# A change to a kernel

A Trainium2 kernel in raw Bass. Each change is traced through the code before it is run; then its result is given, and at the end why.

## The inputs

From the reference program:

~~~python
D_MODEL = 1024
BATCH = 1
SEQ = 1024
DEPTH = 1
DEC_BATCH = 8
DEC_SEQ = 8
PAST_LEN = 4096
PAGE_SIZE = 128
N_Q_HEADS = 8
N_KV_HEADS = 2
HEAD_DIM = 64
GQA_GROUP = N_Q_HEADS // N_KV_HEADS
WINDOW = 128
ATTN_BLOCK = WINDOW
ROPE_THETA = 10000.0
N_RET_HEADS = 4
RET_KEY_DIM = 128
RET_VAL_DIM = 256
RET_CHUNK = 128
RET_THETA = 10000.0
D_FF = ((8 * D_MODEL // 3 + 127) // 128) * 128
DEEPNORM_ALPHA = (2.0 * DEPTH) ** 0.25
DEEPNORM_BETA = (8.0 * DEPTH) ** -0.25
LN_EPS = 1e-5
GN_EPS = 1e-6
NEG_INF = -1e30
Q_W = N_Q_HEADS * HEAD_DIM
KV_W = N_KV_HEADS * HEAD_DIM
RQ_W = N_RET_HEADS * RET_KEY_DIM
RV_W = N_RET_HEADS * RET_VAL_DIM
IN_SPLITS = (Q_W, KV_W, KV_W, RQ_W, RQ_W, RV_W, RV_W, D_MODEL, D_MODEL)
VALUE_GROUPS = (2, 5)
N_IN = sum(IN_SPLITS)
kernel_name = 'hybrid_swa_sink_retention_macaron_deepnorm_step'
_drawn_inputs = setup_inputs
def setup_inputs(seed: int = 0) -> dict:
    key = jax.random.key(seed)
    ks = jax.random.split(key, 16)
    f32 = jnp.float32
    W = min(WINDOW, PAST_LEN)
    x_prompt = jax.random.normal(ks[0], (BATCH, SEQ, D_MODEL), f32)
    x_sample = jax.random.normal(ks[1], (DEC_BATCH, DEC_SEQ, D_MODEL), f32)
    cache_k = jax.random.normal(ks[2], (DEPTH, DEC_BATCH, W, N_KV_HEADS, HEAD_DIM), f32)
    cache_v = jax.random.normal(ks[3], (DEPTH, DEC_BATCH, W, N_KV_HEADS, HEAD_DIM), f32) * DEEPNORM_BETA
    state_ret = jax.random.normal(ks[4], (DEPTH, DEC_BATCH, N_RET_HEADS, RET_KEY_DIM, RET_VAL_DIM), f32) * 0.5
    ln_g = 1.0 + 0.02 * jax.random.normal(ks[5], (DEPTH, 3, D_MODEL), f32)
    ln_b = 0.02 * jax.random.normal(ks[6], (DEPTH, 3, D_MODEL), f32)
    ffn_wi = jax.random.normal(ks[7], (DEPTH, 2, D_MODEL, 2 * D_FF), f32) * (D_MODEL ** -0.5)
    ffn_wo = jax.random.normal(ks[8], (DEPTH, 2, D_FF, D_MODEL), f32) * (D_FF ** -0.5) * DEEPNORM_BETA
    col_scale = jnp.concatenate([jnp.full((w,), DEEPNORM_BETA if gi in VALUE_GROUPS else 1.0, f32) for gi, w in enumerate(IN_SPLITS)])
    w_in = jax.random.normal(ks[9], (DEPTH, D_MODEL, N_IN), f32) * (D_MODEL ** -0.5) * col_scale
    attn_sinks = jax.random.normal(ks[10], (DEPTH, N_Q_HEADS), f32)
    w_br_attn = jax.random.normal(ks[11], (DEPTH, Q_W, D_MODEL), f32) * (Q_W ** -0.5)
    w_br_ret = jax.random.normal(ks[12], (DEPTH, RV_W, D_MODEL), f32) * (RV_W ** -0.5)
    w_o = jax.random.normal(ks[13], (DEPTH, D_MODEL, D_MODEL), f32) * (D_MODEL ** -0.5) * DEEPNORM_BETA
    return {'x_prompt': x_prompt, 'x_sample': x_sample, 'cache_k': cache_k, 'cache_v': cache_v,
            'state_ret': state_ret, 'ln_g': ln_g, 'ln_b': ln_b, 'ffn_wi': ffn_wi, 'ffn_wo': ffn_wo,
            'w_in': w_in, 'attn_sinks': attn_sinks, 'w_br_attn': w_br_attn, 'w_br_ret': w_br_ret, 'w_o': w_o}
def setup_inputs(seed=0):
    import zlib
    import numpy as np
    out = dict(_drawn_inputs(seed))
    spreads = {}
    factors = {}
    for name, (base, spread) in spreads.items():
        noise = np.random.default_rng([zlib.crc32(name.encode()), seed]).standard_normal(out[name].shape)
        drawn = base * np.exp(spread * noise) if base else spread * noise
        out[name] = __import__('jax').numpy.asarray(drawn.astype(out[name].dtype))
    for name, factor in factors.items():
        out[name] = (out[name] * factor).astype(out[name].dtype)
    return out
~~~

## The kernel

This version passes the check below. Parts that the changes do not touch are left out, as marked.

~~~python
from contextlib import ExitStack
import numpy as np
import concourse.bass as bass
from concourse import mybir
F32 = mybir.dt.float32
FR = mybir.dt.float32r
ACT = mybir.ActivationFunctionType
ALU = mybir.AluOpType
AXX = mybir.AxisListType.X
P = 128
D = 1024
KT = D // P
# ... lines 13 to 15 left out
SEQ, DB, DT = 1024, 8, 8
PAST = 4096
T = SEQ + DB * DT
NT = (T + P - 1) // P
SR = DB * DT
BANK = 512
HQ, HKV, HD = 8, 2, 64
GQ = HQ // HKV
HR, DK, DV = 4, 128, 256
WIN = 128
NG = 3
TG = 3 * P
# ... lines 28 to 31 left out
MSLOTS = 4
# ... lines 33 to 35 left out
OFF = {}
# ... lines 37 to 39 left out
    OFF[_n] = _o
# ... lines 41 to 49 left out
STEPS = PRODS * KD
# ... lines 51 to 60 left out
def tokens_of(G):
    return TG if G < NG - 1 else 2 * P + SR
# ... lines 63 to 68 left out
def build_timeline(G):
    last = G == NG - 1
    def su(h, half):
        return [("SU" + "ab"[half], h)] if last else []
    gates = [("GB", f) for f in range(KT)] + [("GA", f) for f in range(KT)]
    merge = []
    def gate():
        k, f = gates.pop(0)
        due = [("MB", merge.pop(0))] if merge else []
# ... lines 78 to 114 stand in the diff
    while gates:
        s += gate()
    s += [("MB", f) for f in merge]
    s += [("A", 0), ("A", 1), ("A", 2), ("WO", 0), ("A", 3)]
    if last:
        s += [("WO", 1), ("WO", 2), ("WO", 3)] + [("LNS", t) for t in range(3)] + [("LNH", t) for t in range(3)]
    else:
# ... lines 122 to 128 stand in the diff
        for kind, x in build_timeline(G):
            g = G + {"+": 1, "-": -1}.get(kind[-1], 0)
            out.append((kind.strip("+-"), g, x, n))
            n += STAGE_PIECES.get(kind, 0)
# ... lines 133 to 137 left out
def slot_of(n):
    return n % MSLOTS
# ... lines 140 to 143 left out
def piece_sources(w):
    def cols(src, off, width, k0, nk):
        return src.rearrange("(k p) n -> p k n", p=P)[:, k0:k0 + nk, off:off + width]
    out = [None] * NPIECES
    for G_, kind, x, n in [(G, k, x, n) for k, G, x, n in TIMELINE]:
        for i in range(STAGE_PIECES.get(kind, 0)):
            if kind == "P":
                out[n + i] = [(512, 0, cols(w["w_in"], OFF["qr"] + x * DK, DK, 2 * i, 2)),
                              (512, DK, cols(w["w_in"], OFF["kr"] + x * DK, DK, 2 * i, 2)),
# ... lines 153 to 160 stand in the diff
                out[n + i] = [(P, 0, cols(w["w_in"], OFF[kind.lower()] + x * P, P, 0, KT))]
            elif kind == "B":
                r = x * DV + i * P
                out[n + i] = [(D, 0, w["w_br_ret"][r:r + P, :].rearrange("p (k n) -> p k n", k=1))]
            elif kind == "A":
                out[n + i] = [(256, 0, cols(w["w_br_attn"], x * 256, 256, 0, 4))]
            elif kind == "WO":
# ... lines 168 to 170 left out
def raw_counts(sources):
    total, out = [0] * RAW, []
    for n in range(NPIECES):
        total[n % RAW] += 16 * (len(sources[n]) if sources[n] else 1)
        out.append(total[n % RAW])
    return out
def hybrid_layer(nc, w, c, o):
    sources = piece_sources(w)
    RAW_AT = raw_counts(sources)
    with ExitStack() as ctx:
        def sem(name):
            return ctx.enter_context(nc.semaphore(name))
        def sb(name, cols, dt=F32, stack=ctx):
            return stack.enter_context(nc.sbuf_tensor(name, [P, cols], dt))
        def at(name, off, cols, dt=F32):
            with ExitStack() as s:
                if off:
                    sb("below_" + name, off, F32, s)
                return sb(name, cols, dt, s)
# ... lines 190 to 192 left out
        def little(name, cols):
# ... lines 194 to 207 left out
        ps = ctx.enter_context(nc.psum_tensor("ps", [P, 8 * BANK], F32))
# ... lines 209 to 233 left out
        def stack(name, cols, dt=F32):
# ... lines 235 to 263 left out
        racc = stack("racc", KT * TG)
# ... lines 265 to 267 left out
        sig = stack("sig", KT * TG)
# ... lines 269 to 281 left out
        hi_ready, lo_ready = sem("hi_ready"), sem("lo_ready")
        piece_used = sem("piece_used")
# ... lines 284 to 323 left out
        m_ready, m_hi_ready, m_lo_ready = sem("m_ready"), sem("m_hi_ready"), sem("m_lo_ready")
# ... lines 325 to 328 left out
        def wslot(n, lo):
            s = slot_of(n)
            return (w_lo4 if lo else w_hi4)[:, s * D:(s + 1) * D]
# ... lines 332 to 338 left out
        def bank(b, rows=P, off=0, n=BANK):
            return ps[0:rows, b * BANK + off:b * BANK + off + n]
        def split_hi(eng, n):
            eng.wait_ge(raw_loaded[n % RAW], RAW_AT[n])
            if n >= MSLOTS:
                eng.wait_ge(piece_used, n - MSLOTS + 1)
            s = n % RAW
            nc.scalar.activation(wslot(n, False), raw[:, s * D:(s + 1) * D], ACT.Copy).then_inc(hi_ready, 1)
        def split_lo(eng, n):
            eng.wait_ge(hi_ready, n + 1)
            s = n % RAW
            nc.vector.tensor_tensor(wslot(n, True), raw[:, s * D:(s + 1) * D], fr(wslot(n, False)),
                                    ALU.subtract).then_inc(lo_ready, 1)
# ... lines 352 to 371 left out
        def part(t, k):
            return t[:, k * 512:(k + 1) * 512]
        def step_source(q, k, s):
            return (part(b11_t3, k), part(b21_t4, k), part(t2, k), part(t1, k), b_raw[s][:], part(b11_t3, k),
                    part(b21_t4, k))[q]
# ... lines 377 to 387 left out
        def sample_heads(dst):
            for par in range(2):
                pr = slice(par * HD, (par + 1) * HD)
                for nkv in range(HKV):
                    src = ps[pr, 2 * BANK + nkv * 256:2 * BANK + (nkv + 1) * 256]\
                        .rearrange("p (b h s t) -> p h s b t", b=DB, h=2, s=2)[:, :, par]
                    out = dst[pr, 2 * nkv * TG:(2 * nkv + 2) * TG].rearrange("p (h c) -> p h c", h=2)[:, :, 2 * P:2 * P + SR]
                    yield par, nkv, src, out.rearrange("p h (b t) -> p h b t", b=DB)
        class Pace:
            def __init__(self, eng, split, start):
                self.eng, self.split, self.n = eng, split, start
            def upto(self, n):
                while self.n < min(n, NPIECES):
                    self.split(self.eng, self.n)
                    self.n += 1
            def stage(self, first, count):
# ... lines 404 to 409 stand in the diff
            def load_x(t, f):
                if f == 0:
                    src = w["x_prompt"][0, t * P:(t + 1) * P, :] if t < NT - 1 else w["x_sample"].rearrange("b t d -> (b t) d")
                else:
# ... lines 414 to 424 left out
            def load_step(f, t):
# ... lines 426 to 439 left out
                if q == 0:
                    sp.dma_start(part(b11_t3, k), even[:, 0:512]).then_inc(d_loaded[s], 16)
                elif q == 1:
                    sp.dma_start(part(b21_t4, k), odd[:, 0:512]).then_inc(d_loaded[s], 16)
# ... lines 444 to 467 left out
            def load_piece(n):
                if n >= RAW:
                    sp.wait_ge(lo_ready, n - RAW + 1)
                s = n % RAW
                for width, off, src in sources[n]:
                    k, cols = src.shape[1], src.shape[2]
# ... lines 474 to 490 left out
            sp.wait_ge(m_ready, KT * NG)
# ... lines 492 to 501 left out
        def _(pool):
            step = [0]
            def link(ins):
                step[0] += 1
                ins.then_inc(pool_step, 1)
                pool.wait_ge(pool_step, step[0])
# ... lines 508 to 516 left out
            def rstd(idx, t):
# ... lines 518 to 521 left out
                nc.gpsimd.tensor_scalar(nmr[0:R, t:t + 1], mv[0:R, 2 * t:2 * t + 1], rs[0:R, t:t + 1], -1.0,
                                        ALU.mult, ALU.mult).then_inc(ln_rstd, 1)
            def affine(k, t):
# ... lines 525 to 532 left out
                nc.gpsimd.tensor_tensor(y_tile(t), y_tile(t), b_rows[0:R, :], ALU.add).then_inc(ln_affine, 1)
# ... lines 534 to 551 left out
            def combos(f, p):
                if p:
                    pool.wait_ge(xb_done, 28 * f + 7 * p)
                elif f:
                    pool.wait_ge(piece_used, NPIECES)
# ... lines 557 to 566 left out
                nc.gpsimd.tensor_tensor(part(tm, 0), b12, b11, sub).then_inc(xb_sum, 1)
                nc.gpsimd.tensor_tensor(part(tm, 1), b22, b12, sub).then_inc(xb_sum, 1)
                pool.wait_ge(xb_sum, v + 1)
                nc.gpsimd.tensor_tensor(part(tm, 2), b22, part(tm, 0), sub).then_inc(xb_sum, 1)
                pool.wait_ge(xb_sum, v + 3)
                nc.gpsimd.tensor_tensor(part(tm, 3), b21, part(tm, 2), sub).then_inc(xb_sum, 1)
            def ffn(f):
# ... lines 574 to 593 left out
                for t in (4, 5):
                    if f:
                        pool.wait_ge(scaled_last, t - 3)
                        nc.gpsimd.tensor_tensor(y_tile(t), y_tile(t), ln_bd[:], ALU.add).then_inc(ln_affine, 1)
# ... lines 598 to 600 left out
            for kind, G, x, n in TIMELINE:
# ... lines 602 to 606 left out
                elif kind == "P" and G == NG - 1 and x == 0:
                    pool.wait_ge(piece_used, n)
# ... lines 609 to 629 left out
                elif kind == "KVA" and G == NG - 1:
                    pool.wait_ge(piece_used, n)
# ... lines 632 to 653 left out
        def _(act):
            act.dma_start(ident[:], c["ident"]).then_inc(ident_loaded, 16)
            act.dma_start(fold[:], c["fold"]).then_inc(ident_loaded, 16)
            def xT_evac(v, t, dst, width, col):
                R = rows_of(t)
                act.wait_ge(xt_done, v + 1)
                pair = ps[:, xt_base(v) * BANK:][:, 0:KT * P].rearrange("p (k c) -> p k c", k=KT)[:, :, 0:R]
                out = dst[:].rearrange("p (k c) -> p k c", c=width)[:, :, col:col + R]
                nc.scalar.activation(out, pair, ACT.Copy).then_inc(xT_hi_ready, 1)
# ... lines 663 to 755 left out
            def ffn(f):
# ... lines 757 to 770 left out
                for t in range(3, STEPS):
# ... lines 772 to 778 left out
                    if f == 0 and t in (6 * KD + 6, 6 * KD + 8, 6 * KD + 10):
                        x = (t - 6 * KD - 6) // 2
                        xT_evac(x, x, xg_hi, TG, x * P)
            pace = Pace(act, split_hi, 0)
            ffn(0)
            pace.upto(MSLOTS + 1)
# ... lines 785 to 788 left out
            def link(ins):
                chain[0] += 1
                ins.then_inc(act_step, 1)
                act.wait_ge(act_step, chain[0])
            n_unit = [0]
            n_tile = [0]
            for kind, G, x, n in TIMELINE:
                g = HR * G + x
                TGn = tokens_of(G)
                k = STAGE_PIECES.get(kind, 0)
                if k:
                    pace.stage(n, k)
                if kind == "XT":
                    xT_evac(3 * G + x, 3 * G + x, xg_hi, TG, x * P)
                elif kind == "P":
# ... lines 804 to 806 left out
                        if G == NG - 1 and x >= 2:
                            act.wait_ge(su_done, 2 * (x - 1))
                    for t0, nt, R in parts_of(G):
                        src = ps[0:R, 0:3 * BANK].rearrange("p (t c) -> p t c", t=3)[:, t0:t0 + nt, 2 * DK:]
# ... lines 811 to 818 stand in the diff
                        src = ps[0:R, 3 * BANK:6 * BANK].rearrange("p (t c) -> p t c", t=3)[:, t0:t0 + nt, 0:DV]
                        dst = gs[0:R, (g % 2) * 3 * DV:(g % 2 + 1) * 3 * DV].rearrange("p (t c) -> p t c", t=3)[:, t0:t0 + nt, :]
                        ins = nc.scalar.activation(dst, src, ACT.Silu)
                    ins.then_inc(gs_ready, 1)
                elif kind == "TR":
# ... lines 824 to 826 left out
                    nc.scalar.activation(qT[:, 0:TGn], bank(0, n=TGn), ACT.Copy).then_inc(qkT_ready, 1)
                    nc.scalar.activation(kT[:, 0:TGn], bank(1, n=TGn), ACT.Copy).then_inc(qkT_ready, 1)
                elif kind == "PVQ":
# ... lines 830 to 832 left out
                    for i, (t0, nt, R) in enumerate(parts_of(G)):
                        ins = nc.scalar.activation(orow[0:R, t0 * DV:(t0 + nt) * DV],
                                                   ps[0:R, 6 * BANK + t0 * DV:6 * BANK + (t0 + nt) * DV], ACT.Copy,
                                                   scale=qdec_t[0:R, HR * i + x:HR * i + x + 1])
                    ins.then_inc(o_ready, 1)
                elif kind == "T":
                    act.wait_ge(t_done, g + 1)
                    b = 4 if x < HR - 1 else 6
                    src = ps[:, b * BANK:(b + 2) * BANK].rearrange("p (e c) -> p e c", e=2)[:, :, 0:TGn]
                    dst = orT_hi[:].rearrange("p (e c) -> p e c", e=2)[:, :, 0:TGn]
                    nc.scalar.activation(dst, src, ACT.Copy).then_inc(or_hi_ready, 1)
                elif kind in ("GB", "GA"):
                    act.wait_ge(piece_used, n + 1)
                    b = gate_bank(G, x + (KT if kind == "GA" else 0))
                    if kind == "GA":
# ... lines 848 to 850 left out
                    nc.scalar.activation(sig[:, x * TG:x * TG + TGn], bank(b, n=TGn), ACT.Sigmoid).then_inc(sig_done, 1)
# ... lines 852 to 864 left out
                elif kind == "TRK":
                    act.wait_ge(trk_done, G + 1)
                    link(nc.scalar.activation(kaT[:, 0:P], ka_prev[:], ACT.Copy))
                    nc.scalar.activation(kaT[:, P:P + TGn], bank(5, n=TGn), ACT.Copy).then_inc(kaT_ready, 1)
# ... lines 869 to 881 left out
                elif kind == "KC":
                    act.wait_ge(kc_tr, 1)
                    nc.scalar.activation(kcT[:], ps[:, 6 * BANK:8 * BANK], ACT.Copy).then_inc(kcT_ready, 1)
# ... lines 885 to 897 left out
                elif kind in ("AP", "SP"):
# ... lines 899 to 902 left out
                    if kind == "AP":
                        nc.scalar.activation(probT[:], ps[:, 0:2 * BANK], ACT.Copy).then_inc(pT_ready, 1)
# ... lines 905 to 919 left out
                elif kind == "A":
                    act.wait_ge(m_ready, KT * G + 2 * x + 2)
                    if x >= 3:
                        wo_n = [nn for kk, gg, xx, nn in TIMELINE if (kk, gg, xx) == ("WO", G, x - 3)][0]
                        act.wait_ge(piece_used, wo_n + 2)
# ... lines 925 to 929 left out
            act.wait_ge(piece_used, NPIECES)
# ... lines 931 to 945 left out
        def _(dve):
            step = [0]
            def link(ins):
                step[0] += 1
                ins.then_inc(dve_step, 1)
                dve.wait_ge(dve_step, step[0])
# ... lines 952 to 956 left out
            def xT_evac(v, t, dst_hi, dst_lo, width, col):
                R = rows_of(t)
                dve.wait_ge(xT_hi_ready, v + 1)
                pair = ps[:, xt_base(v) * BANK:][:, 0:KT * P].rearrange("p (k c) -> p k c", k=KT)[:, :, 0:R]
                hi = fr(dst_hi[:].rearrange("p (k c) -> p k c", c=width)[:, :, col:col + R])
                lo = dst_lo[:].rearrange("p (k c) -> p k c", c=width)[:, :, col:col + R]
                tt(lo, pair, hi, ALU.subtract).then_inc(xT_lo_ready, 1)
# ... lines 964 to 972 left out
            def affine(k, t):
# ... lines 974 to 981 left out
                tt(y_tile(t), y_tile(t), b_rows[0:R, :], ALU.add).then_inc(ln_affine_v, 1)
# ... lines 983 to 988 left out
            def affine_shift(k, t):
                dve.wait_ge(dve_step, scaled[k, t])
                tt(y_tile(t), y_tile(t), ln_bd[0:rows_of(t), :], ALU.add).then_inc(ln_affine_v, 1)
# ... lines 992 to 1011 left out
            def w_sum(f, g, i):
                u = UNITS * f + g
                if i == 0:
# ... lines 1015 to 1022 left out
                    tt(ws1[:], wa21[:], wa22[:], ALU.add).then_inc(u_dve, 1)
# ... lines 1024 to 1033 left out
            def step_lo(f, t):
# ... lines 1035 to 1037 left out
                if q == 1:
                    if k == 0:
                        dve.wait_ge(prod_done, product(f, UNITS, 0))
                    tt(part(t1, k), b_raw[s][:], part(b11_t3, k), ALU.subtract).then_inc(t1_ready, 1)
                if 2 * KD - 1 <= t < 3 * KD - 1:
# ... lines 1043 to 1045 left out
                    tt(part(t2, k2), b_raw[s2][:], part(t1, k2), ALU.subtract).then_inc(t2_ready, 1)
                tt(h_lo[s][:], h_raw[s][:], fr(h_hi[s][:]), ALU.subtract)
                tt(b_lo[s][:], step_source(q, k, s), fr(b_hi[s][:]), ALU.subtract).then_inc(d_lo_ready, 1)
                if q == 3:
                    dve.wait_ge(t2_ready, n + 1)
                    tt(part(b21_t4, k), part(b21_t4, k), part(t2, k), ALU.subtract).then_inc(t4_ready, 1)
                elif q == 4:
                    tt(part(b11_t3, k), part(t2, k), part(b11_t3, k), ALU.subtract).then_inc(t3_ready, 1)
# ... lines 1054 to 1056 left out
            def h_sums(f, u):
# ... lines 1058 to 1064 left out
                tt(part(tm, 0), a21, a22, ALU.add).then_inc(s_sum, 1)
                tt(part(tm, 3), a11, a21, ALU.subtract).then_inc(s_sum, 1)
                dve.wait_ge(s_sum, 3 * u + 1)
                tt(part(tm, 1), part(tm, 0), a11, ALU.subtract).then_inc(s_sum, 1)
                dve.wait_ge(s_sum, 3 * u + 3)
                tt(part(tm, 2), a12, part(tm, 1), ALU.subtract).then_inc(s_ready, 1)
            def h2_of(u):
                dve.wait_ge(g2_ready, u + 1)
                dve.wait_ge(u2_ready, u + 1)
                stt(u2_h2[:], q_g2[:], 0.5, u2_h2[:], ALU.mult, ALU.mult).then_inc(h2_ready, 1)
# ... lines 1075 to 1078 left out
            def up_step(f, g, i):
# ... lines 1080 to 1086 left out
                if i == 1:
# ... lines 1088 to 1092 left out
                    tt(q_g2[:], s1[:], two_banks(0), ALU.add).then_inc(q_ready, 1)
                elif i == 2:
# ... lines 1095 to 1098 left out
                    tt(g1[:], s1[:], two_banks(2), ALU.add).then_inc(c11_ready, 1)
                elif i == 3:
# ... lines 1101 to 1106 left out
                    tt(u1_h1[:], q_g2[:], two_banks(0), ALU.add).then_inc(u3_ready, 1)
                elif i == 4:
# ... lines 1109 to 1113 left out
                    tt(u2_h2[:], u1_h1[:], two_banks(4), ALU.add).then_inc(u2_ready, 1)
                    tt(q_g2[:], q_g2[:], two_banks(4), ALU.add).then_inc(q_ready, 1)
                elif i == 5:
                    dve.wait_ge(u2_ready, u + 1)
                    tt(u1_h1[:], u1_h1[:], two_banks(0), ALU.add).then_inc(u1_ready, 1)
                elif i == 6:
                    dve.wait_ge(q_ready, 2 * u + 2)
                    tt(q_g2[:], q_g2[:], two_banks(4), ALU.add).then_inc(c12_ready, 1)
# ... lines 1122 to 1131 left out
                if i == 5:
                    dve.wait_ge(u1_ready, u + 1)
                    dve.wait_ge(g1_ready, u + 1)
                    stt(u1_h1[:], g1[:], 0.5, u1_h1[:], ALU.mult, ALU.mult).then_inc(h1_ready, 1)
# ... lines 1136 to 1147 left out
            def y_out(f, q, t, half, scale, src):
# ... lines 1149 to 1151 left out
                stt(yh, yh, scale, src, ALU.mult, ALU.add).then_inc(tile_out, 1)
            def product_evac(f, q):
                if q == 1:
                    last_y.clear()
                for i in range(4):
                    src = bank(down_bank(q, i))
                    product_done(f, q, i)
                    if q == 1:
                        dve.wait_ge(tile_out, 28 * f + 4)
                        tt(part(c11, i), part(u_sum, i), src, ALU.add).then_inc(tile_out, 1)
                    elif q in (2, 5):
                        dve.wait_ge(tile_out, 28 * f + 4 * q)
                        tt(part(u_sum, i), part(u_sum, i), src, ALU.add).then_inc(tile_out, 1)
# ... lines 1165 to 1173 left out
                if q in (1, 4):
                    out = es_b if q == 1 else es_a
                    dve.wait_ge(es_ready, 3 * f + (1 if q == 1 else 2))
                    tt(out[:], es_a[:], bank(7), ALU.add).then_inc(es_ready, 1)
# ... lines 1178 to 1186 left out
            def sample_out(f, half):
# ... lines 1188 to 1190 left out
                stt(y_half(t, half), y_half(t, half), ALPHA, bank(7, SR), ALU.mult, ALU.add).then_inc(y8_out, 1)
# ... lines 1192 to 1226 left out
            def ffn(f):
# ... lines 1228 to 1249 left out
                for t in range(3, STEPS):
                    step_lo(f, t)
                    step_extras(f, t)
                    if f == 0 and t in (6 * KD + 6, 6 * KD + 8, 6 * KD + 10):
                        x = (t - 6 * KD - 6) // 2
                        xT_evac(x, x, xg_hi, xg_lo, TG, x * P)
            pace = Pace(dve, split_lo, 0)
            ffn(0)
            pace.upto(MSLOTS)
# ... lines 1259 to 1264 left out
            pace.upto(MSLOTS + 1)
# ... lines 1266 to 1270 left out
            def rope(G, R, src, t, cs, half, heads, dst1, dst2):
# ... lines 1272 to 1277 left out
                tt(a3, s3, cos.unsqueeze(1).to_broadcast([R, n2, half]), ALU.mult)
                link(tt(b3, s3, sin.unsqueeze(1).to_broadcast([R, n2, half]), ALU.mult))
                return a3, b3
            n_unit = [0]
            for kind, G, x, n in TIMELINE:
                g = HR * G + x
# ... lines 1284 to 1290 stand in the diff
                elif G == 0 and kind == "G" and x == 2:
                    affine_shift(0, 6)
                elif G == 0 and kind == "G" and x == 3:
                    affine_scale(0, 7)
                elif G == 0 and kind == "GB" and x == 0:
                    affine_shift(0, 7)
                if kind == "XT":
                    xT_evac(3 * G + x, 3 * G + x, xg_hi, xg_lo, TG, x * P)
                elif kind == "P":
                    dve.wait_ge(piece_used, n + 4)
# ... lines 1301 to 1304 left out
                    for t in range(3):
# ... lines 1306 to 1311 left out
                        ins = tt(ov[:, :, 1, :], av[:, :, 1, :], bv[:, :, 0, :], ALU.add)
                        if t < 2:
                            link(ins)
                    ins.then_inc(rope_read, 1)
                elif kind == "G":
# ... lines 1317 to 1319 left out
                    for i, (t0, nt, R) in enumerate(parts_of(G)):
                        src = qk[0:R, :].rearrange("p (t c) -> p t c", t=3)[:, t0:t0 + nt, DK:]
                        dst = kdec[0:R, (g % 2) * 3 * DK:(g % 2 + 1) * 3 * DK].rearrange("p (t c) -> p t c", t=3)[:, t0:t0 + nt, :]
                        ins = nc.vector.tensor_scalar(dst, src, kdec_t[0:R, HR * i + x:HR * i + x + 1], None, ALU.mult)
                    ins.then_inc(kdec_ready, 1)
                elif kind == "TR" and G == NG - 1:
                    dve.wait_ge(qkT_ready, 2 * g + 1)
                    tt(qT_m[:].rearrange("p (b c) -> p b c", b=DB),
                       qT[:, 2 * P:2 * P + SR].unsqueeze(1).to_broadcast([P, DB, SR]),
                       batch_cols[:].rearrange("p (b c) -> p b c", b=DB), ALU.mult).then_inc(qTm_ready, 1)
# ... lines 1330 to 1357 left out
                elif kind == "PVQ":
                    if G == NG - 1:
# ... lines 1360 to 1362 left out
                        for half in range(2):
                            tt(kdec_m[0:SR, half * 4 * DK:(half + 1) * 4 * DK].rearrange("p (b c) -> p b c", b=4),
                               kdec[0:SR, (3 * (g % 2) + 2) * DK:(3 * (g % 2) + 3) * DK].unsqueeze(1).to_broadcast([SR, 4, DK]),
                               batch_rows[0:SR, 4 * half:4 * half + 4].unsqueeze(2).to_broadcast([SR, 4, DK]),
                               ALU.mult).then_inc(kdm_ready, 1)
# ... lines 1368 to 1389 left out
                elif kind in ("SUa", "SUb"):
# ... lines 1391 to 1393 left out
                    nc.vector.scalar_tensor_tensor(out=sl, in0=sl, scalar=CD_SAMPLE[x], in1=ps[:, 6 * BANK:8 * BANK],
                                                   op0=ALU.mult, op1=ALU.add).then_inc(st_ready, 1)
                elif kind == "T":
# ... lines 1397 to 1399 left out
                    hi = fr(orT_hi[:].rearrange("p (e c) -> p e c", e=2)[:, :, 0:TGn])
                    lo = orT_lo[:].rearrange("p (e c) -> p e c", e=2)[:, :, 0:TGn]
                    tt(lo, src, hi, ALU.subtract).then_inc(or_lo_ready, 1)
                elif kind == "B":
                    for f in range(KT):
                        if f < KT - 1:
                            dve.wait_ge(b_done, 7 * g + f + 1)
                        else:
                            dve.wait_ge(piece_used, n + 2)
                        dst = racc[:, f * TG:f * TG + TGn]
                        if x == 0:
                            ins = nc.vector.tensor_copy(dst, bank([2, 0, 1][f % 3], n=TGn))
                        else:
                            ins = tt(dst, dst, bank([2, 0, 1][f % 3], n=TGn), ALU.add)
                        ins.then_inc(racc_done, 1)
                elif kind == "MB":
# ... lines 1416 to 1418 left out
                    rf = racc[:, x * TG:x * TG + TGn]
                    tt(rf, rf, sig[:, x * TG:x * TG + TGn], ALU.mult).then_inc(mb_done, 1)
                elif kind == "KVA":
                    dve.wait_ge(piece_used, n + 2)
                    for t in range(3):
# ... lines 1424 to 1427 left out
                        ov = ka[0:R, t * P:(t + 1) * P].rearrange("p (q s c) -> p q s c", s=2, c=HD // 2)
                        tt(ov[:, :, 0, :], av[:, :, 0, :], bv[:, :, 1, :], ALU.subtract)
                        ins = tt(ov[:, :, 1, :], av[:, :, 1, :], bv[:, :, 0, :], ALU.add)
                        if t < 2:
# ... lines 1432 to 1438 stand in the diff
                        dve.wait_ge(trq_done, 3 * G + 1)
                    a3, b3 = rope(G, R, bank(t, R), t, cs_att, HD // 2, HQ, None, None)
                    ob = qa[0:R, (t % 2) * 512:(t % 2 + 1) * 512].rearrange("p (g n s c) -> p n g s c", g=GQ, n=HKV, s=2)
                    av = a3.rearrange("p (n g s) c -> p n g s c", n=HKV, s=2)
                    bv = b3.rearrange("p (n g s) c -> p n g s c", n=HKV, s=2)
                    tt(ob[:, :, :, 0, :], av[:, :, :, 0, :], bv[:, :, :, 1, :], ALU.subtract)
                    tt(ob[:, :, :, 1, :], av[:, :, :, 1, :], bv[:, :, :, 0, :], ALU.add).then_inc(qa_ready, 1)
                    dve.wait_ge(qa_ready, 3 * G + t + 1)
                elif kind in ("AS", "SS"):
                    u = n_unit[0]
                    n_unit[0] += 1
                    wd = 2 * WIN if kind == "AS" else 192
# ... lines 1451 to 1457 left out
                    if kind == "AS":
                        t, nkv = units_of(G)[x]
                        msk = att_mask[:, 256:512] if (G or t) else att_mask[:, 0:256]
                        ins = nc.vector.scalar_tensor_tensor(
                            out=p3, in0=ps[:, 3 * BANK:5 * BANK].rearrange("p (q c) -> p q c", q=4), scalar=HD ** -0.5,
                            in1=msk.unsqueeze(1).to_broadcast([P, 4, 256]), op0=ALU.mult, op1=ALU.add)
                        snk = sinks[:, nkv * 4:nkv * 4 + 4]
                    else:
                        for nkv in range(HKV):
                            ins = nc.vector.scalar_tensor_tensor(
                                out=pb[:, nkv * 384:(nkv + 1) * 384], in0=bank(3 + nkv, n=384), scalar=HD ** -0.5,
                                in1=att_mask_s[:], op0=ALU.mult, op1=ALU.add)
                    ins.then_inc(sm_read, 1)
                    dve.wait_ge(sm_read, u + 1)
                    link(nc.vector.tensor_reduce(mx_, p3, AXX, ALU.max))
                    if kind == "AS":
                        link(tt(mx_, mx_, snk, ALU.max))
                        tt(esd_, snk, mx_, ALU.subtract)
                    else:
                        s2 = sinks_s[:, 0:HKV].unsqueeze(2).to_broadcast([P, 2, 2])
                        m2 = mx_.rearrange("p (n b) -> p n b", b=2)
                        link(tt(m2, m2, s2, ALU.max))
                        tt(esd_.rearrange("p (n b) -> p n b", b=2), s2, m2, ALU.subtract)
                    nc.vector.tensor_scalar(nmx[:, s0:s0 + 4], mx_, -1.0, None, ALU.mult).then_inc(nmx_ready, 1)
                elif kind == "FIN":
# ... lines 1483 to 1488 left out
                    link(tt(den_, rsum[:, s0:s0 + 4], es[:, s0:s0 + 4], ALU.add))
                    link(nc.vector.reciprocal(rden_, den_))
                    tt(p3, p3, rden_.unsqueeze(2).to_broadcast([P, 4, wd]), ALU.mult).then_inc(p_ready, 1)
# ... lines 1492 to 1500 left out
                    hi = fr(oaT_hi[:].rearrange("p (k c) -> p k c", k=4)[:, :, t * P:t * P + R])
                    lo = oaT_lo[:].rearrange("p (k c) -> p k c", k=4)[:, :, t * P:t * P + R]
                    tt(lo, bank(2).rearrange("p (k c) -> p k c", k=4)[:, :, 0:R], hi, ALU.subtract).then_inc(oa_lo_ready, 1)
                elif kind == "A":
# ... lines 1505 to 1518 stand in the diff
                    hi = fr(mT_hi[:, b:b + 2 * TG].rearrange("p (f c) -> p f c", f=2)[:, :, 0:TGn])
                    lo = mT_lo[:, b:b + 2 * TG].rearrange("p (f c) -> p f c", f=2)[:, :, 0:TGn]
# ... lines 1521 to 1526 stand in the diff
                            wait_affine(dve, 0, t)
                        if q < 5:
                            dve.wait_ge(wo_done, 5 * (4 * G + x) + q + 1)
                        else:
                            dve.wait_ge(piece_used, n + 2)
                        ysl = y[0:R, t * D + (q % 2) * 512:t * D + (q % 2) * 512 + 512]
                        stt(ysl, ysl, ALPHA if x == 0 else 1.0, bank([2, 5, 6, 7][(6 * x + q) % 4], R), ALU.mult, ALU.add)\
# ... lines 1534 to 1537 left out
            dve.wait_ge(piece_used, NPIECES)
# ... lines 1539 to 1541 left out
            for i in range(4):
# ... lines 1543 to 1546 left out
                link(nc.vector.bn_stats(st6[:, 12 * t:12 * t + 6], y_half(t, 0)))
                nc.vector.bn_aggr(mv[:, 2 * t:2 * t + 2], st6[:, 12 * t:12 * t + 12]).then_inc(ln_aggr, 1)
            for t in range(4, 8):
                dve.wait_ge(ln_hat, hat_count(2, t))
                dst = two_banks(LAST_BANK[t]) if t in DVE_AFFINE[2] else y_tile(t)
                tt(dst, two_banks(LAST_BANK[t]), ln_gd[:], ALU.mult).then_inc(scaled_last, 1)
            for t in (6, 7):
                dve.wait_ge(scaled_last, t - 3)
                tt(y_tile(t), two_banks(LAST_BANK[t]), ln_bd[:], ALU.add).then_inc(ln_affine_v, 1)
        @block.tensor
        def _(pe):
# ... lines 1558 to 1601 left out
            def sample_product(f, g, i):
                s = u_slot(g, i)
                xs, c0, first, last = {0: (xs1, 0, True, False), 2: (xs2, 0, False, True),
# ... lines 1605 to 1618 left out
            def up_product(f, g, i):
# ... lines 1620 to 1641 left out
                b0 = (2, 0, 2, 0, 4, 0, 4)[i]
# ... lines 1643 to 1690 left out
            def ffn(f):
# ... lines 1692 to 1719 left out
                last = STEPS - 3
                pe.wait_ge(d_lo_ready, STEPS * f + last + 2)
                for i in (0, 1):
                    for t in (last, last + 1):
                        down_tile(f, 6, i, t % KD, t % 3)
                pe.wait_ge(d_lo_ready, STEPS * f + last + 3)
                for i in (0, 1):
                    down_tile(f, 6, i, KD - 1, (last + 2) % 3).then_inc(tile_done, 1)
                for t in (last, last + 1, last + 2):
                    ins = down_tile(f, 6, 2, t % KD, t % 3)
                ins.then_inc(tile_done, 1)
                for t in (last, last + 1, last + 2):
# ... lines 1732 to 1741 stand in the diff
                            R = rows_of(3 * G + t)
                            a = k * TG + t * P
                            ins = three(bank(b0 + t, R, 0, width), xg_hi[:, a:a + R], xg_lo[:, a:a + R],
                                        wh[:, kk * width:(kk + 1) * width], wl[:, kk * width:(kk + 1) * width],
                                        k == 0, k == KT - 1)
                    ins.then_inc(piece_used, 1)
            def gate(n, b, G):
                TGn = tokens_of(G)
                pe.wait_ge(lo_ready, n + 1)
                wh, wl = wslot(n, False), wslot(n, True)
                for k in range(KT):
                    ins = three(bank(b, n=TGn), wh[:, k * P:(k + 1) * P], wl[:, k * P:(k + 1) * P],
                                xg_hi[:, k * TG:k * TG + TGn], xg_lo[:, k * TG:k * TG + TGn], k == 0, k == KT - 1)
                ins.then_inc(piece_used, 1)
            for kind, G, x, n in TIMELINE:
                g = HR * G + x
                TGn = tokens_of(G)
                last_group = G == NG - 1
                if kind == "XT":
                    pe.wait_ge(m_ready, KT * (G - 1) + min(2 * x + 6, KT))
                    wait_affine(pe, 0, 3 * G + x)
                    xT_pe(3 * G + x, 3 * G + x)
                elif kind == "P":
# ... lines 1765 to 1777 left out
                    token_major(n, 4, 2, 512, 0, G)
                elif kind == "G":
                    if g == 0:
                        pe.wait_ge(tile_out, 28)
                    if g:
                        pe.wait_ge(gs_ready, g)
# ... lines 1784 to 1790 stand in the diff
                    for s in range(2):
                        for t in range(3):
                            R = rows_of(3 * G + t)
                            ins = nc.tensor.transpose(bank(s, P, t * P, R),
                                                      qk[0:R, t * 2 * DK + s * DK:t * 2 * DK + (s + 1) * DK], ident[0:R, 0:R])
                    ins.then_inc(tr_done, 1)
                elif kind == "SKV":
# ... lines 1798 to 1810 left out
                    vb, kb = (g % 2) * 3 * DV, (g % 2) * 3 * DK
                    for t in range(2):
                        ins = mm(bank(7, P, t * DV, DV), kdec[:, kb + t * DK:kb + (t + 1) * DK], v_r[:, vb + t * DV:vb + (t + 1) * DV],
                                 start=True, stop=True)
                    ins.then_inc(kv_done, 1)
                    if not last_group:
                        pe.wait_ge(gs_ready, g + 1)
                        mm(bank(3, P, 0, DV), kdec[:, kb + 2 * DK:kb + 3 * DK], v_r[:, vb + 2 * DV:vb + 3 * DV],
                           start=True, stop=True).then_inc(kv_done, 1)
                elif kind == "PVQ":
# ... lines 1821 to 1865 left out
                elif kind == "B":
                    pe.wait_ge(lo_ready, n + 2)
# ... lines 1868 to 1879 left out
                    ins.then_inc(piece_used, 2)
# ... lines 1881 to 2003 left out
                elif kind == "A":
                    pe.wait_ge(lo_ready, n + 1)
# ... lines 2006 to 2008 left out
                    if x == 2:
                        pe.wait_ge(m_ready, KT * G + 2)
                    if x == 3:
                        pe.wait_ge(m_ready, KT * G + 4)
                    b0 = 0 if x % 2 == 0 else 3
# ... lines 2014 to 2018 left out
                    ins.then_inc(piece_used, 1)
                elif kind == "WO":
                    pe.wait_ge(lo_ready, n + 2)
# ... lines 2022 to 2038 left out
                    ins.then_inc(piece_used, 2)
# ... lines 2040 to 2123 left out
~~~

## The check

Each version is built for the chip and then run in the instruction-level simulator with its race detector on. The run must end, and the outputs must be finite and agree with the reference within bounds. A version can fail by a data race, a semaphore race, a deadlock, NaN or inf, wrong values, a read of memory that it has not written, or a refusal by the build. The simulator fills memory that was never written with NaN and refuses most reads of bytes that still belong to an earlier tile.

## Change 1, to the kernel above

~~~diff
--- before.py
+++ after.py
@@ -78,37 +78,35 @@
         if k == "GB":
             merge.append(f)
         return due + [(k, f)]
-    s = [("P", 0), ("G", 0), ("TR", 0), ("SKV", 0)]
+    s = [("P", 0), ("G", 0), ("TR", 0), ("G2", 0), ("SKV", 0)]
     if G:
         s += [("LNH-", t) for t in range(3)]
     for h in range(1, HR):
-        s += [("P", h), ("PVQ", h - 1), ("G", h)] + su(h - 1, 0) + [("TR", h)]
-        if h >= 2:
-            s.append(("B", h - 2))
-        s += su(h - 1, 1) + [("T", h - 1), ("SKV", h)]
+        s += [("P", h), ("PVQ", h - 1), ("G", h)] + su(h - 1, 0) + [("TR", h), ("G2", h)] + su(h - 1, 1)
+        s += [("SKV", 1), ("T", 0)] if h == 1 else [("B", h - 2), ("T", h - 1), ("SKV", h)]
     first = [("GB", f) for f in range(gates_before_attention(G))]
     gates = gates[len(first):]
     s += [first[0], ("B", 2), ("PVQ", 3), first[1]] + su(3, 0) + [first[2]] + su(3, 1)
-    s += ([first[3]] if last else []) + [("T", 3), first[-1], ("B", 3), ("KVA", 0), ("QA", 0), ("TRK", 0)]
+    s += ([first[3]] if last else []) + [("T", 3), first[-1], ("B", 3), ("KVA", 0), ("QA", 0), ("RQ", 0), ("TRK", 0), ("RQ", 1)]
     s += [("MB", f) for _, f in first]
     if last:
         s.append(("KC", 0))
     for t in range(3):
-        s += gate() + [("TRQ", t)]
+        s += gate() + [("TRQ", t)] + ([("RQ", 2)] if t == 0 else [])
     nu = len(units_of(G))
-    s += [("AS", 0)] + gate() + [("AS", 1), ("FIN", 0)] + gate()
+    s += [("AS", 0)] + gate() + [("FIN", 0), ("AS", 1)] + gate()
     for u in range(nu):
         s.append(("AP", u))
+        if u + 1 < nu or last:
+            s.append(("FIN", u + 1))
         if u + 2 < nu:
             s.append(("AS", u + 2))
         elif last and u + 2 == nu:
             s.append(("SS", 0))
-        elif not last:
+        else:
             s += gate()
-        if u + 1 < nu or last:
-            s.append(("FIN", u + 1))
         s.append(("AV", u))
-        if u + 2 < nu or last:
+        if u + 2 < nu or (last and u + 1 < nu):
             s += gate()
     if last:
         s += [("SP", 0)] + gate() + [("SV", 0)]
@@ -122,7 +120,7 @@
         s += [("XT+", 0), ("WO", 1), ("XT+", 1), ("WO", 2), ("XT+", 2), ("WO", 3)]
         s += [("LNS", t) for t in range(3)]
     return s
-STAGE_PIECES = {"P": 4, "G": 2, "B": 2, "GB": 1, "GA": 1, "QA": 4, "KVA": 2, "A": 1, "WO": 2}
+STAGE_PIECES = {"P": 4, "G": 1, "G2": 1, "B": 2, "GB": 1, "GA": 1, "QA": 4, "KVA": 2, "A": 1, "WO": 2}
 def numbered_timeline():
     out, n = [], 0
     for G in range(NG):
@@ -153,8 +151,8 @@
                               (512, 2 * DK, cols(w["w_in"], OFF["vr"] + x * DV, DV, 2 * i, 2))]
             elif kind == "QA":
                 out[n + i] = [(512, 0, cols(w["w_in"], OFF["qa"], 512, 2 * i, 2))]
-            elif kind == "G":
-                out[n + i] = [(256, 0, cols(w["w_in"], OFF["gr"] + x * DV, DV, 4 * i, 4))]
+            elif kind in ("G", "G2"):
+                out[n + i] = [(256, 0, cols(w["w_in"], OFF["gr"] + x * DV, DV, 4 * (kind == "G2"), 4))]
             elif kind == "KVA":
                 out[n + i] = [(256, 0, cols(w["w_in"], OFF["ka"], 256, 4 * i, 4))]
             elif kind in ("GA", "GB"):
@@ -404,6 +402,8 @@
                 ahead = AHEAD_M if first + count < NPIECES - 3 else 2
                 held = count if count == 2 else 1
                 self.upto(first + count + ahead - held + 1 if count != 2 else first + 2 + MSLOTS - 2)
+            def stage_part(self, first, count, part):
+                self.upto(first + part + MSLOTS - 1)
         block = ctx.enter_context(nc.Block())
         @block.sync
         def _(sp):
@@ -811,8 +811,8 @@
                         dst = v_r[0:R, (g % 2) * 3 * DV:(g % 2 + 1) * 3 * DV].rearrange("p (t c) -> p t c", t=3)[:, t0:t0 + nt, :]
                         ins = nc.scalar.activation(dst, src, ACT.Copy)
                     ins.then_inc(v_ready, 1)
-                elif kind == "G":
-                    act.wait_ge(piece_used, n + 2)
+                elif kind == "G2":
+                    act.wait_ge(piece_used, n + 1)
                     if g >= 2:
                         act.wait_ge(gn_done, g - 1)
                     for t0, nt, R in parts_of(G):
@@ -1284,7 +1284,7 @@
                 TGn = tokens_of(G)
                 last_group = G == NG - 1
                 k = STAGE_PIECES.get(kind, 0)
-                if k:
+                if k and kind not in ("A", "WO"):
                     pace.stage(n, k)
                 if G == 0 and kind == "G" and x == 1:
                     affine_scale(0, 6)
@@ -1432,7 +1432,7 @@
                             link(ins)
                     ins.then_inc(ka_ready, 1)
                     dve.wait_ge(ka_ready, G + 1)
-                elif kind == "TRQ":
+                elif kind == "RQ":
                     t = x
                     R = rows_of(3 * G + t)
                     if t == 2:
@@ -1505,14 +1505,11 @@
                     dve.wait_ge(piece_used, n + 1)
                     dve.wait_ge(sig_done, 16 * (G + 1))
                     b0 = 0 if x % 2 == 0 else 3
-                    for f2 in range(2):
-                        sf = sig[:, (2 * x + f2) * TG:(2 * x + f2) * TG + TGn]
-                        ins = tt(sf, sf, bank(b0 + f2, n=TGn), ALU.mult)
-                    link(ins)
-                    for f2 in range(2):
-                        f = 2 * x + f2
-                        sf = sig[:, f * TG:f * TG + TGn]
-                        tt(sf, sf, racc[:, f * TG:f * TG + TGn], ALU.add).then_inc(m_ready, 1)
+                    pair = [t[:, 2 * x * TG:(2 * x + 2) * TG].rearrange("p (f c) -> p f c", f=2)[:, :, 0:TGn] for t in (sig, racc)]
+                    prod = ps[:, b0 * BANK:(b0 + 2) * BANK].rearrange("p (f c) -> p f c", f=2)[:, :, 0:TGn]
+                    link(tt(pair[0], pair[0], prod, ALU.mult))
+                    tt(pair[0], pair[0], pair[1], ALU.add).then_inc(m_ready, 2)
+                    pace.stage(n, k)
                     dve.wait_ge(m_hi_ready, 4 * G + x + 1)
                     src = sig[:, 2 * x * TG:(2 * x + 2) * TG].rearrange("p (f c) -> p f c", f=2)[:, :, 0:TGn]
                     b = (x % 3) * 2 * TG
@@ -1521,6 +1518,8 @@
                     tt(lo, src, hi, ALU.subtract).then_inc(m_lo_ready, 1)
                 elif kind == "WO":
                     for q in range(6):
+                        if q in (1, 3):
+                            pace.stage_part(n, k, q // 2)
                         t = 3 * G + q // 2
                         R = rows_of(t)
                         if x == 0 and q % 2 == 0:
@@ -1732,10 +1731,10 @@
                     down_tile(f, 6, 3, t % KD, t % 3).then_inc(step_done, 1)
             pe.wait_ge(ident_loaded, 32)
             ffn(0)
-            def token_major(n, npieces, kper, width, b0, G):
-                for i in range(npieces):
-                    pe.wait_ge(lo_ready, n + i + 1)
-                    wh, wl = wslot(n + i, False), wslot(n + i, True)
+            def token_major(n, npieces, kper, width, b0, G, first=0):
+                for i in range(first, first + npieces):
+                    pe.wait_ge(lo_ready, n + i + 1 - first)
+                    wh, wl = wslot(n + i - first, False), wslot(n + i - first, True)
                     for kk in range(kper):
                         k = i * kper + kk
                         for t in range(3):
@@ -1784,7 +1783,9 @@
                         pe.wait_ge(r_ready, g)
                         if x >= 2:
                             pe.wait_ge(or_lo_ready, g - 1)
-                    token_major(n, 2, 4, DV, 3, G)
+                    token_major(n, 1, 4, DV, 3, G)
+                elif kind == "G2":
+                    token_major(n, 1, 4, DV, 3, G, 1)
                 elif kind == "TR":
                     pe.wait_ge(rope_read, g + 1)
                     pe.wait_ge(v_ready, g + 1)
~~~

### Trace

1. Hunks in diff order.
 - `build_timeline`: a `G2` stage after each `TR`, `T 0` and `SKV 1` swapped, new `RQ` entries before `TRK`, after `TRK` and after `TRQ 0`, `FIN`/`AS` swapped, one gate moved.
 - `STAGE_PIECES`: `G` 2 becomes `G` 1 plus `G2` 1.
 - `piece_sources`: the two halves of `gr` columns.
 - `Pace.stage_part`: new.
 - ACT: Silu evacuation moves to `G2`, banks 3-5, `gs`, `gs_ready`.
 - DVE: `A`/`WO` leave the common `pace.stage`; query rope moves from `TRQ` to `RQ` (banks 0-2, `qa`, `qa_ready`); `A` merges pairs (`sig`, `racc`, banks 0-1 or 3-4, `m_ready` +2) and then paces; `WO` paces at q 1 and 3.
 - PE: `token_major` gains `first`; `G` and `G2` each run one piece.

2. Piece arithmetic of G/G2. `G` has number n and `G2` n+1, since `TR` and `SU` have no pieces. Sources: `4 * (kind == "G2")` gives k0 = 0, then 4, so k 0..3 and 4..7. On PE, `G` runs i=0: wait `lo_ready` n+1, k=0..3, start at k=0. `G2` runs i=1 with first=1: with its own n, wait n+1+1-1 = n+1, slot `wslot(n)`, k=4..7, stop at k=7. Each increments `piece_used` once, so the total per head stays 2. The numbers close.

3. Can the open group in banks 3-5 be disturbed between `G` and `G2`? The stages between them on PE are `TR` (`bank(s, ...)`, s = 0 and 1) and `SUa`, whose result DVE reads from banks 6-7. The Trainium skill's PSUM page confines the clearing of a first matmul to its own bank and quadrants, so banks 3-5 keep their partial sums. Closed.

4. Does ACT at `G2` read complete banks? `act.wait_ge(piece_used, n + 1)` with the number of `G2` covers the second half. `gs_ready` rises once per head as before, and PE `SKV` asks `gs_ready` g+1 before writing bank 3. In every timeline branch `G2` precedes `SKV h`. The order of `T 0` after `SKV 1` rests partly on left-out waits of `T` and `SKV`; the printed lines show no conflict there.

5. Merged `A`. `prod` views two adjacent banks as [128, 2, 384 or 320]; `pair` views `sig` and `racc` with step 384. Only one PSUM input per instruction. The multiply is linked before the in-place add. `m_ready` goes 2, 4, 6, 8 per group; printed waits are KT*G+2, KT*G+4, KT*G+2x+2, min(2x+6, KT) and KT*NG, all even. Each is met by the completed pair. Closed.

6. Pacing of `A`. With `A 0` numbered n, DVE waits `piece_used` n+1 before it splits; is piece n already split? The preceding gate, first = n-1, runs `upto(n - 1 + 1 + AHEAD_M)`. `AHEAD_M` is on a left-out line, but the formula's one held slot plus the ahead slots fits MSLOTS = 4 with 3, and the two-piece case uses MSLOTS-2 in the same way. So pieces to n+2 are split. `A 0` adds to n+3, `A 1` to n+4, `A 2` to n+5.
 `WO 0` is n+3, n+4: at q=1 `upto(n+6)`, at q=3 `upto(n+7)`. `A 3` = n+5 and `WO 1` begins at n+6, so no consumer waits on a piece that DVE has yet to reach. ACT's split of first+3 waits `piece_used` first, which PE reaches by itself. No cycle.

7. `FIN`/`AS` order. `FIN u+1` now precedes `AS u+2`. At u = nu-2 in the last group `SS` is still emitted, and at u = nu-1 `FIN nu` follows it. Each unit's `AS` or `SS` precedes its own `FIN` on all engines. Gate count is kept: in the last group the gate after the last `AV` moves ahead of it. Slot waits for these stages are left out.

8. Moved rope: who orders the read of banks 0-2? The branch reads in full: `elif kind == "RQ":`, `t = x`, `R = rows_of(...)`, `if t == 2: dve.wait_ge(trq_done, 3 * G + 1)`, then `rope(G, R, bank(t, R), ...)`. For t=0 and t=1 it has no wait on `piece_used`. By contrast `KVA` starts with `dve.wait_ge(piece_used, n + 2)`. Rope's six left-out lines receive no piece number and define the names `a3, b3, s3, cos, sin, n2`.

9. How was it ordered before? In the old timeline at least one gate, and MBs, lay between `QA` and `TRQ 0`. With QA = m..m+3, that gate has first = m+4. DVE's `pace.stage(m+4, 1)` runs `upto(m+8)`; its last `split_lo` (m+7) waits `hi_ready` m+8, and ACT's `split_hi(m+7)` waits `piece_used` m+7-4+1 = m+4. So all four QA pieces were done before the rope, through the pacing.

10. And now? `RQ 0` stands directly after `QA`. DVE's last wait is QA's own stage: count 4, held 1, `upto(m + 4 + 3)`. Its last piece m+6 needs `piece_used` m+6-3 = m+3, that is, three of the four QA pieces. The fourth, i=3, writes k=6 and 7 into banks 0, 1 and 2 on PE with no wait from DVE. Could `lo_ready` order it? PE only needs `lo_ready` m+4, long granted, so PE may still be in m+3 when DVE reads bank 0.

11. Could `RQ 1` be saved by `TRK`? Possibly by left-out lines, but `RQ 0` comes first. Could a DVE branch for `QA` hold a wait? The printed chain goes `KVA` directly to `RQ`; only the region between `TR` and `PVQ` is left out, and no printed line shows one there. If `AHEAD_M` were 4, piece m+7 would ask `piece_used` m+4 and close it; step 6's slot count argues for 3.

12. Nature of the failure: a VectorE read and a TensorE write on bank 0 with no semaphore between them. The Trainium skill's PSUM page says the hardware does not arbitrate such a pair and reports a collision with wrong data. The values would also be partial sums lacking k=6,7, but the unordered pair itself is met first, in group 0 at `RQ 0`.

13. Weighing. G/G2 and merged `A` close on printed lines, and the new pacing with `AHEAD_M` taken as 3. The rope move loses the gate that implicitly ordered QA's last piece before it. The forecast is a data race on PSUM bank 0, with a remaining chance of a pass through an unseen wait or a larger `AHEAD_M`.

Verdict before the run: it fails with a data race (chance of passing: 22 in 100).

### Result

The version failed with a data race.

~~~text
PsumBankConflict: PSUM bank conflict (core 0): DVE READ(ps) and the earlier PE WRITE(ps) both use PSUM bank 0, partitions 0-31, and nothing orders them: the earlier instruction is PE instruction #4496 and engine DVE is only synchronized with PE instructions through #4484.
Prior Instruction I-14304 :  PE Matmult out=[dt.float32@ps_set:[[4096, 128], [1, 512]]] in=[dt.float32r@w_hi4_set+1536:[[4096, 128], [1, 512]], dt.float32r@xg_lo_set+2688:[[3072, 128], [1, 128]]] start_tensor_calc=False stop_tensor_calc=True tile_size=(128, 128) tile_position=(0, 0) 
Current Instruction I-6394 : DVE TensorTensor out=[dt.float32@tA_set:[[512, 128], [1, 512]]] in=[dt.float32@ps_set:[[4096, 128], [1, 512]], dt.float32@cs_att_set:[[192, 128], [0, 16], [1, 32]]] op=AluOpType.mult 
~~~

## Trying a fix

Step 10 found it. The write, slot 1 and `xg_lo` offset 2688 = 7 * 384, is QA's fourth piece at k=7, t=0. #4484 is 12 matmuls before #4496, the third piece's end. `RQ` must wait for `piece_used` at its own `n`, which counts all four.

~~~diff
--- before.py
+++ after.py
@@ -1434,4 +1434,5 @@
                     dve.wait_ge(ka_ready, G + 1)
                 elif kind == "RQ":
+                    dve.wait_ge(piece_used, n)
                     t = x
                     R = rows_of(3 * G + t)
~~~

`RQ 0` has n = m+4, reached only after QA's fourth piece, so all three banks are complete; `RQ 1` has the same number. `RQ 2` has m+5, the gate that PE runs before the `TRQ 0` already awaited. QA's pieces were split earlier, so no cycle arises. Left-out waits behind the `FIN`/`AS` swap and behind `T 0` after `SKV 1` remain the risk of a second, hidden fault. Chance of passing: 80 in 100.

The patched version passed the check.

The run confirms that the wait orders the rope after QA's fourth piece; the patched version was not run on a chip. It cures the fault and keeps every part of the change. `RQ 0` reads only bank 0, whose last write is #4496, so the wait also holds it for the rest of the fourth piece; `piece_used` rises only at a piece's end and offers no earlier count. That this piece also writes banks 1 and 2, and where `trq_done` rises, rests on PE's left-out `QA` and `TRQ` branches; the message shows only bank 0. Only `RQ 0` needs the line. `RQ 1` repeats its count, and `trq_done` already covers the gate at `RQ 2`. No run tested the other hunks alone.

## Why change 1 failed

A PSUM read must be ordered against every TensorE write to its bank and quadrant, and a read that needs the whole sum must come after the last write of the accumulation. Here the reader's `piece_used` count decides, and `RQ` had no such wait of its own. Before the move, a gate stood between QA and the rope, and that gate's pacing carried DVE to the fourth piece.

A chip can be harmed. By the Trainium skill's PSUM page, a TensorE write and a VectorE read on one bank and quadrant are not arbitrated; k=6 and k=7 could also be missing from the sums.

The trace in hindsight. The forecast was right, and step 10 decided it.

Step 11 is false in "only the region between `TR` and `PVQ` is left out": the DVE chain also lacks lines 1368 to 1389 and 1492 to 1500, and the latter hide a branch header. Its doubt about an unseen QA wait is settled, since the message shows none reaching the fourth piece.

Step 12 is too strong in "The values would also be partial sums lacking k=6,7": the message names #4496, the matmul that ends bank 0's accumulation, as the earlier instruction, so in the run's order bank 0 was already complete. The loss is possible, not certain.

Steps 6, 9 and 10 took `AHEAD_M` as 3 from a left-out line; 4 would have ordered the fourth piece, so the result supports 3. Steps 4 and 7 left waits of `T`, `SKV` and the softmax stages open; the failing run does not settle them, but the patched version leaves those stages as they are and passed.

To carry over. When a timeline change moves a PSUM reader closer to its producer, count which completed piece the reader's engine has actually waited for, including waits that came only through the stages formerly in between, as here through their weight-split pacing.
